# A change to a kernel

A Trainium2 kernel in Tile. Each change is traced through the code before it is run; then its result is given, and at the end why.

## The reference

~~~python
import math
import jax, jax.numpy as jnp
from jax import lax
import numpy as np
D_MODEL = 1024
BATCH = 1
SEQ = 256
DEPTH = 1
DEC_BATCH = 1
DEC_SEQ = 2048
PAST_LEN = 512
GRID_W = 64
N_HEADS = 4
HEAD_DIM = 64
V_DIM = 2 * HEAD_DIM
ATTN_WIDTH = N_HEADS * V_DIM
QK_WIDTH = N_HEADS * 2 * HEAD_DIM
N_FOUR_GROUPS = 4
FOUR_GROUP = 128
FOUR_WIDTH = N_FOUR_GROUPS * FOUR_GROUP
PROJ_WIDTH = 2 * QK_WIDTH + ATTN_WIDTH + FOUR_WIDTH
MIX_WIDTH = ATTN_WIDTH + FOUR_WIDTH
D_FF = 4 * D_MODEL
ROPE_BASE = 10000.0
ROPE_AXIS_DIM = HEAD_DIM // 2
Q_BLOCK = 128
EPS = 1e-6
kernel_name = "hybrid_diffattn_fnet_prefix_dit_step"
def rms_norm(x, g):
    xf = x.astype(jnp.float32)
    y = xf * lax.rsqrt(jnp.mean(xf * xf, axis=-1, keepdims=True) + EPS)
    return (y * g.astype(jnp.float32)).astype(x.dtype)
def adaln(cvec, w_mod, b_mod):
    m = jax.nn.silu(cvec) @ w_mod + b_mod
    return jnp.split(m[:, None, :], 6, axis=-1)
def rope_tables(n):
    rows = n // GRID_W
    row = jnp.broadcast_to(jnp.arange(rows)[:, None], (rows, GRID_W)).reshape(n).astype(jnp.float32)
    col = jnp.broadcast_to(jnp.arange(GRID_W)[None, :], (rows, GRID_W)).reshape(n).astype(jnp.float32)
    inv = ROPE_BASE ** (-jnp.arange(0, ROPE_AXIS_DIM, 2, dtype=jnp.float32) / ROPE_AXIS_DIM)
    ang_r = (row[:, None] * inv)[:, None, None, :]
    ang_c = (col[:, None] * inv)[:, None, None, :]
    return jnp.cos(ang_r), jnp.sin(ang_r), jnp.cos(ang_c), jnp.sin(ang_c)
def rotate_half_pairs(x, cos, sin):
    x1, x2 = jnp.split(x, 2, axis=-1)
    cos = cos.astype(x.dtype)
    sin = sin.astype(x.dtype)
    return jnp.concatenate([x1 * cos - x2 * sin, x2 * cos + x1 * sin], axis=-1)
def apply_axial_rope(x, tables):
    cos_r, sin_r, cos_c, sin_c = tables
    xr, xc = jnp.split(x, 2, axis=-1)
    return jnp.concatenate([rotate_half_pairs(xr, cos_r, sin_r), rotate_half_pairs(xc, cos_c, sin_c)], axis=-1)
def project(h, w_in, q_g, k_g):
    b, n, _ = h.shape
    p = h @ w_in
    q, k, v, f = jnp.split(p, [QK_WIDTH, 2 * QK_WIDTH, 2 * QK_WIDTH + ATTN_WIDTH], axis=-1)
    q = rms_norm(q.reshape(b, n, N_HEADS, 2, HEAD_DIM), q_g)
    k = rms_norm(k.reshape(b, n, N_HEADS, 2, HEAD_DIM), k_g)
    v = v.reshape(b, n, N_HEADS, V_DIM)
    f = f.reshape(b, n, N_FOUR_GROUPS, FOUR_GROUP)
    return q, k, v, f
def diff_lambda(lq1, lk1, lq2, lk2, lam_init):
    l1 = jnp.exp(jnp.sum(lq1.astype(jnp.float32) * lk1.astype(jnp.float32)))
    l2 = jnp.exp(jnp.sum(lq2.astype(jnp.float32) * lk2.astype(jnp.float32)))
    return l1 - l2 + lam_init
def diff_attention(q, k, v, lam):
    b, nq, h, _, dh = q.shape
    nblk = nq // Q_BLOCK
    scale = 1.0 / math.sqrt(dh)
    qb = q.reshape(b, nblk, Q_BLOCK, h, 2, dh).transpose(1, 0, 2, 3, 4, 5)
    def one_block(qblk):
        s = jnp.einsum('bqhmd,bkhmd->bhmqk', qblk, k).astype(jnp.float32) * scale
        p = jax.nn.softmax(s, axis=-1)
        a = p[:, :, 0] - lam * p[:, :, 1]
        return jnp.einsum('bhqk,bkhe->bqhe', a.astype(v.dtype), v)
    o = lax.map(one_block, qb)
    return o.transpose(1, 0, 2, 3, 4).reshape(b, nq, h, V_DIM)
def fourier_mix(f, w_four):
    b, n, _, _ = f.shape
    spec = jnp.fft.fft2(f.astype(jnp.float32), axes=(1, 3), norm='ortho').real.astype(f.dtype)
    return jnp.einsum('bngc,gce->bnge', spec, w_four).reshape(b, n, FOUR_WIDTH)
def merge(attn, four, subln_g, lam_init, w_out):
    b, n = attn.shape[:2]
    a = rms_norm(attn, subln_g) * (1.0 - lam_init)
    return jnp.concatenate([a.reshape(b, n, ATTN_WIDTH), four], axis=-1) @ w_out
def sq_relu_mlp(h, w1, w2):
    return jnp.square(jax.nn.relu(h @ w1)) @ w2
def setup_inputs(seed: int = 0) -> dict:
    key = jax.random.key(seed)
    ks = jax.random.split(key, 24)
    f32 = jnp.float32
    nrm = lambda k, shape, s: (jax.random.normal(k, shape, f32) * s)
    return {
        'x_prompt': nrm(ks[0], (BATCH, SEQ, D_MODEL), 1.0),
        'x_sample': nrm(ks[1], (DEC_BATCH, DEC_SEQ, D_MODEL), 1.0),
        'c': nrm(ks[2], (DEC_BATCH, D_MODEL), 1.0),
        'cache_k': nrm(ks[3], (DEC_BATCH, DEPTH, PAST_LEN, N_HEADS, 2, HEAD_DIM), 1.0),
        'cache_v': nrm(ks[4], (DEC_BATCH, DEPTH, PAST_LEN, N_HEADS, V_DIM), 1.0),
        'c_ctx': nrm(ks[5], (D_MODEL,), 1.0),
        'w_mod': nrm(ks[6], (DEPTH, D_MODEL, 6 * D_MODEL), 0.5 * D_MODEL ** -0.5),
        'b_mod': nrm(ks[7], (DEPTH, 6 * D_MODEL), 0.02),
        'norm1_g': 1.0 + nrm(ks[8], (DEPTH, D_MODEL), 0.02),
        'w_in': nrm(ks[9], (DEPTH, D_MODEL, PROJ_WIDTH), D_MODEL ** -0.5),
        'q_norm_g': 1.0 + nrm(ks[10], (DEPTH, HEAD_DIM), 0.02),
        'k_norm_g': 1.0 + nrm(ks[11], (DEPTH, HEAD_DIM), 0.02),
        'lambda_q1': nrm(ks[12], (DEPTH, HEAD_DIM), 0.1),
        'lambda_k1': nrm(ks[13], (DEPTH, HEAD_DIM), 0.1),
        'lambda_q2': nrm(ks[14], (DEPTH, HEAD_DIM), 0.1),
        'lambda_k2': nrm(ks[15], (DEPTH, HEAD_DIM), 0.1),
        'subln_g': 1.0 + nrm(ks[16], (DEPTH, V_DIM), 0.02),
        'w_four': nrm(ks[17], (DEPTH, N_FOUR_GROUPS, FOUR_GROUP, FOUR_GROUP), FOUR_GROUP ** -0.5),
        'w_out': nrm(ks[18], (DEPTH, MIX_WIDTH, D_MODEL), MIX_WIDTH ** -0.5),
        'norm2_g': 1.0 + nrm(ks[19], (DEPTH, D_MODEL), 0.02),
        'w1': nrm(ks[20], (DEPTH, D_MODEL, D_FF), D_MODEL ** -0.5),
        'w2': nrm(ks[21], (DEPTH, D_FF, D_MODEL), D_FF ** -0.5),
    }
def reference(x_prompt, x_sample, c, cache_k, cache_v, c_ctx, w_mod, b_mod, norm1_g, w_in,
              q_norm_g, k_norm_g, lambda_q1, lambda_k1, lambda_q2, lambda_k2, subln_g,
              w_four, w_out, norm2_g, w1, w2):
    xp = x_prompt
    xs = x_sample
    tables = rope_tables(xs.shape[1])
    new_k, new_v = [], []
    for l in range(DEPTH):
        lam_init = 0.8 - 0.6 * math.exp(-0.3 * l)
        lam = diff_lambda(lambda_q1[l], lambda_k1[l], lambda_q2[l], lambda_k2[l], lam_init)
        sh1, sc1, g1, sh2, sc2, g2 = adaln(c_ctx[None, :], w_mod[l], b_mod[l])
        h = rms_norm(xp, norm1_g[l]) * (1 + sc1) + sh1
        q, k, v, f = project(h, w_in[l], q_norm_g[l], k_norm_g[l])
        attn = diff_attention(q, k, v, lam)
        mix = merge(attn, fourier_mix(f, w_four[l]), subln_g[l], lam_init, w_out[l])
        xp = xp + g1 * mix
        h = rms_norm(xp, norm2_g[l]) * (1 + sc2) + sh2
        xp = xp + g2 * sq_relu_mlp(h, w1[l], w2[l])
        new_k.append(k)
        new_v.append(v)
        sh1, sc1, g1, sh2, sc2, g2 = adaln(c, w_mod[l], b_mod[l])
        h = rms_norm(xs, norm1_g[l]) * (1 + sc1) + sh1
        q, k, v, f = project(h, w_in[l], q_norm_g[l], k_norm_g[l])
        q = apply_axial_rope(q, tables)
        k = apply_axial_rope(k, tables)
        k_all = jnp.concatenate([cache_k[:, l].astype(k.dtype), k], axis=1)
        v_all = jnp.concatenate([cache_v[:, l].astype(v.dtype), v], axis=1)
        attn = diff_attention(q, k_all, v_all, lam)
        mix = merge(attn, fourier_mix(f, w_four[l]), subln_g[l], lam_init, w_out[l])
        xs = xs + g1 * mix
        h = rms_norm(xs, norm2_g[l]) * (1 + sc2) + sh2
        xs = xs + g2 * sq_relu_mlp(h, w1[l], w2[l])
    new_cache_k = jnp.stack(new_k, axis=1)
    new_cache_v = jnp.stack(new_v, axis=1)
    return (xp, xs, new_cache_k, new_cache_v)
_drawn_inputs = setup_inputs
def setup_inputs(seed=0):
    import zlib
    import numpy as np
    out = dict(_drawn_inputs(seed))
    spreads = {}
    factors = {'cache_k': 4.783,
     'cache_v': 4.024,
     'norm1_g': 3.117,
     'q_norm_g': 8.0,
     'k_norm_g': 2.759,
     'lambda_q1': 8.0,
     'lambda_k1': 3.667,
     'lambda_q2': 64.0,
     'lambda_k2': 8.0,
     'subln_g': 23.943,
     'norm2_g': 6.17}
    for name, (base, spread) in spreads.items():
        noise = np.random.default_rng([zlib.crc32(name.encode()), seed]).standard_normal(out[name].shape)
        drawn = base * np.exp(spread * noise) if base else spread * noise
        out[name] = __import__('jax').numpy.asarray(drawn.astype(out[name].dtype))
    for name, factor in factors.items():
        out[name] = (out[name] * factor).astype(out[name].dtype)
    return out
~~~

## The kernel

This version passes the check below. Parts that the changes do not touch are left out, as marked.

~~~python
import math
from contextlib import ExitStack
import numpy as np
import concourse.bass as bass
import concourse.tile as tile
from concourse import mybir
from concourse.masks import make_identity
F32 = mybir.dt.float32
F32R = mybir.dt.float32r
AF = mybir.ActivationFunctionType
ALU = mybir.AluOpType
AX = mybir.AxisListType
# ... lines 13 to 16 left out
KD = D // P
# ... lines 18 to 31 left out
def body(tc, a, out):
    nc = tc.nc
    ctx = ExitStack()
    with ctx:
# ... lines 36 to 66 left out
        nlam = cst("nlam", [P, 1])
# ... lines 68 to 98 left out
        def setup_gains(pool, lq):
# ... lines 100 to 107 left out
            nc.vector.tensor_reduce(ls, lq[:, 0:2, :], axis=AX.X, op=ALU.add)
            nc.scalar.activation(ls, ls, AF.Exp)
            nc.vector.tensor_sub(nlam, ls[:, 1:2], ls[:, 0:1])
            nc.vector.tensor_scalar_add(nlam, nlam, -LAM_INIT)
# ... lines 112 to 130 left out
        def mod_group_v(t2, pps, gi, w):
            pm = pps.tile([P, 4, 2], F32, tag="pm", name=f"pm{gi}")
            for s in range(2):
                acc = t2(f"macc{gi}_{s}")
                for k in range(KD):
# ... lines 136 to 138 left out
                    else:
                        nc.vector.scalar_tensor_tensor(acc, wk, sc, acc, op0=ALU.mult, op1=ALU.add)
# ... lines 141 to 153 left out
        def norm(pool, xt, nm, dst=None):
# ... lines 155 to 157 left out
            nc.vector.tensor_scalar(ss, ss, 1.0 / D, EPS, op0=ALU.mult, op1=ALU.add)
# ... lines 159 to 174 left out
        with ExitStack() as c1:
# ... lines 176 to 203 left out
            def squares(i, m, single=False):
# ... lines 205 to 209 left out
                nc.vector.tensor_reduce(ss[:, m * 8:m * 8 + 8], sq.rearrange("p (g d) -> p g d", d=64), axis=AX.X, op=ALU.add)
                c = slice(m * 8, m * 8 + 8) if single else slice(0, 16)
                if m == 1 or single:
                    nc.vector.tensor_scalar(ss[:, c], ss[:, c], 1.0 / 64, EPS, op0=ALU.mult, op1=ALU.add)
# ... lines 214 to 344 left out
            with tc.manual_schedule():
                with tc.tile_pool(name="p0r", bufs=3) as rows, tc.tile_pool(name="p0m", bufs=KD - 3, side="right") as more:
# ... lines 347 to 360 left out
                    for k in range(KD):
                        for gi in range(3):
                            nc.tensor.matmul(pr[gi][0:2, :], cols[:, k:k + 9:8], wm[k][:, gi * 512:gi * 512 + 512], start=(k == 0), stop=(k == KD - 1))
                        for s in range(2):
# ... lines 365 to 367 left out
                            else:
                                nc.vector.scalar_tensor_tensor(acc[s], wk, sc, acc[s], op0=ALU.mult, op1=ALU.add)
# ... lines 370 to 375 left out
                with tc.tile_pool(name="p0h", bufs=6, reuse_waits="tile") as halves:
# ... lines 377 to 399 left out
                    def h_mod(dst, pt, k, eng):
                        sc, sh = scale1[:, k, 1:2], modc[:, k, 1:2]
                        if eng is nc.vector:
                            nc.vector.tensor_scalar(dst, pt[:, k % 4, :], sc, sh, op0=ALU.mult, op1=ALU.add)
# ... lines 404 to 557 left out
        with ExitStack() as c2:
# ... lines 559 to 641 left out
            with tc.manual_schedule():
# ... lines 643 to 651 left out
                nc.gpsimd.tensor_scalar(kn[:, 0:1], ident[:, 0:1], -1.0, 0.0, op0=ALU.mult, op1=ALU.add)
# ... lines 653 to 658 left out
                def group_parts(h):
# ... lines 660 to 664 left out
                    nc.gpsimd.tensor_scalar(r[:, :, 2, :], f32(r[:, :, 1, :]), -1.0, 0.0, op0=ALU.mult, op1=ALU.add)
                    nc.gpsimd.tensor_scalar(l[:, :, 2, :], f32(l[:, :, 1, :]), -1.0, 0.0, op0=ALU.mult, op1=ALU.add)
# ... lines 667 to 722 left out
        with ExitStack() as c3_:
# ... lines 724 to 756 left out
            class Group:
# ... lines 758 to 810 left out
                def combine(self, j):
                    nk, tot = self.hd.nk, self.tot[j]
                    nc.vector.tensor_reduce(tot[:, 0:2], self.sm[j][:, :, 0:self.hd.nbk], axis=AX.X, op=ALU.add)
                    nc.vector.reciprocal(tot[:, 2:3], tot[:, 1:2])
                    (nc.vector if j and self.vcomb else nc.gpsimd).tensor_scalar(tot[:, 3:4], tot[:, 0:1], tot[:, 2:3], nlam, op0=ALU.mult, op1=ALU.mult)
                    nc.gpsimd.tensor_scalar(self.s0e[:, j:j + 1], tot[:, 0:1], tot[:, 0:1], EPS, op0=ALU.mult, op1=ALU.mult)
                    if j and self.vcomb:
                        return
                    for x in range(2):
# ... lines 820 to 824 left out
                        nc.gpsimd.tensor_scalar(p, p, tot[:, 3:4], 0.0, op0=ALU.mult, op1=ALU.add)
                        nc.gpsimd.tensor_add(d, d, p)
                def piece(self, b):
                    x = int(b * 512 >= PCUT)
                    d = self.p0[1][:, b * 512:b * 512 + 512]
                    nc.vector.scalar_tensor_tensor(d, self.p1[1, x][:, b * 512 - x * PCUT:b * 512 - x * PCUT + 512],
                                                   self.tot[1][:, 3:4], d, op0=ALU.mult, op1=ALU.add)
# ... lines 832 to 879 left out
                def o5(self):
                    nc.vector.scalar_tensor_tensor(self.oss[:, 0:2], self.oss[:, 0:2], 1.0 / P, self.s0e, op0=ALU.mult, op1=ALU.add)
                    pow_mhalf(self.oss[:, 2:4], self.oss[:, 0:2], 2)
                def o6(self):
                    for j in range(2):
                        c = slice(j * P, j * P + P)
                        nc.gpsimd.tensor_scalar(self.o[:, c], self.o[:, c], self.oss[:, 2 + j:3 + j], 0.0, op0=ALU.mult, op1=ALU.add)
                        (nc.gpsimd if self.end else nc.sync).dma_start(att[self.hd.tok0 + self.g * 2 + j][:, self.hd.hc], self.o[:, c])
            ev, GR = [], []
            def add(t, fn, *args):
# ... lines 890 to 908 left out
            for h in range(H):
                hd = Head(0, h)
                base = h * 32 * T
                add(base - 18 * T + 0.7 if h else -3.04 * T, hd.load_k)
                add(base - 14 * T + 0.7 if h else 0.9 * T, hd.load_v)
                for g in range(hd.ng):
                    gr = Group(hd, g)
                    GR.append(gr)
                    add(base - 3 * T if base else -3.03 * T, gr.qload)
                    for st in range(4):
                        j, m = divmod(st, 2)
                        t0 = base + st * T
                        for b in range(hd.nbk):
                            add(t0 + (SC["f"][m][b] - 1) * T, gr.fill, j, m, b)
                            add(t0 + (SC["r"][m][b] - 1) * T, gr.rowmax, j, m, b)
                            add(t0 + SC["e"][m][b] * T, gr.exp, j, m, b)
                        add(t0 + (CB[m] - 1) * T, gr.comb, j, m)
                        if m:
                            add(t0 + CC * T, gr.combine, j)
                    for n, kb in enumerate(range(0, hd.nkt, 2)):
                        w = base + (AVS + (0, 0, 1, 1, 1, 2, 2, 3, 3, 3)[n]) * T
                        add(w + PV["tr"][n] * T, gr.tr, kb)
                        add(w + PV["ah"][n] * T, gr.ah, kb)
                        if kb not in FULL:
                            add(w + PV["al"][n] * T, gr.al, kb)
                        add(w + PV["mu"][n] * T, gr.mul, kb)
                    w = base + (AVS + 5) * T
                    for n, fn in enumerate((gr.o1, gr.o2, gr.o3, gr.o4, gr.o5, gr.o6)):
                        if gr.last and n > 2:
                            LASTO.append(fn)
                        else:
                            add(w + (OT[1] + 0.05 if gr.last and n == 2 else OT[n]) * T, fn)
                    base += 4 * T
            add(base - 16 * T, load_wout)
# ... lines 943 to 1024 left out
        LEFT = {1: "a11", 2: "a12", 3: "s4", 4: "a22", 5: "s1", 6: "s2", 7: "s3"}
# ... lines 1026 to 1052 left out
        def w_ahead():
# ... lines 1054 to 1056 left out
            nc.vector.tensor_add(R["s1"], R["a21"], R["a22"])
            nc.vector.tensor_sub(R["s2"], R["s1"], R["a11"])
# ... lines 1059 to 1076 left out
        NTH = NT // P // 2
        seq = [i + s * NTH for i in (2, 3, 4, 5, 0, 1, 6, 7, 8) for s in range(2)]
        LAST = seq[-1]
        fss = cst("fss", [P, 4])
        with ExitStack() as c4, ExitStack() as c4x, ExitStack() as c4w:
# ... lines 1082 to 1093 left out
            def w_split(hf, k0=0, k1=KD):
                c = slice(hf * 512, hf * 512 + 512)
                wh, wl = WO[hf]
                for k in range(k0, k1):
                    nc.scalar.copy(wh[k], WOUT[k][:, c])
                    nc.vector.tensor_sub(wl[k], WOUT[k][:, c], f32(wh[k]))
            def x_load(i):
                src = a["x_prompt"][0][i * P:i * P + P] if i < 2 else a["x_sample"][0][i * P - NP:i * P - NP + P]
                if i == LAST:
                    XT[i] = [f32(ms2s.tile([P, 2, 384], F32R, tag="sh", name=f"xo{i}_{hf}", bufs=2)).rearrange("p a b -> p (a b)")[:, 0:512]
                             for hf in range(2)]
                    for hf in range(2):
                        nc.sync.dma_start(XT[i][hf], src[:, hf * 512:hf * 512 + 512])
                else:
                    XT[i] = tx.tile([P, D], F32, tag="x", name=f"xo{i}", bufs=3)
                    nc.sync.dma_start(XT[i], src)
            def mix_load(i):
                mT = tx.tile([P, 8, P], F32, tag="mT", name=f"mT{i}")
                nc.sync.dma_start(mT[:, 4:8, :], four[:, i * P:i * P + P].rearrange("(k p) t -> p k t", p=P))
                am = tx.tile([P, 512], F32, tag="am", name=f"am{i}")
                nc.sync.dma_start(am, att[i])
                M[i] = am, mT
            def mix(i, rest=False):
                am, mT = M[i]
                pm = pp.tile([P, 4, P], F32, tag="pm", name=f"pmx{i}", bufs=1)
                for k in range(4):
                    nc.tensor.transpose(pm[:, k, :], am[:, k * P:k * P + P], ident)
                nc.scalar.activation(mT[:, 0:4, :], pm, AF.Copy, scale=cols[:, 96:97])
                if rest:
                    m_split(i, 0)
                    return
                mh = tm.tile([P, KD, P], F32R, tag="mh", name=f"mh{i}")
                ml = tm.tile([P, KD, P], F32R, tag="ml", name=f"ml{i}")
                nc.vector.tensor_copy(mh, mT)
                nc.vector.tensor_sub(ml, mT, f32(mh))
                M[i] = mh, ml
            def m_split(i, k):
                mT = M[i][1]
                if i not in MS:
                    MS[i] = [tm.tile([P, KD, P], F32R, tag=f"m{x}", name=f"m{x}{i}") for x in "hl"]
                mh, ml = MS[i]
                nc.vector.tensor_copy(mh[:, k:k + 4, :], mT[:, k:k + 4, :])
                nc.vector.tensor_sub(ml[:, k:k + 4, :], mT[:, k:k + 4, :], f32(mh[:, k:k + 4, :]))
            def x_half(i, hf):
                return XT[i][hf] if i == LAST else XT[i][:, hf * 512:hf * 512 + 512]
            def out_mm(i, hf, ks=range(KD), first=True, last=True):
                mh, ml = MS.get(i) or M[i]
                if first:
                    PS[i, hf] = pp.tile([P, 512], F32, tag="po", name=f"po4_{i}_{hf}", bufs=3)
                po = PS[i, hf]
                wh, wl = WO[hf]
                for n, k in enumerate(ks):
                    mm3(po, mh[:, k, :], ml[:, k, :], wh[k], wl[k], first and not n, last and n == len(ks) - 1)
            def out_post(i, hf):
                s = 1 if i < 2 else 0
                gt = t4.tile([P, 512], F32, tag="gt", name=f"gt{i}_{hf}")
                nc.vector.tensor_mul(gt, PS.pop((i, hf)), g1[s][:, hf * 512:hf * 512 + 512])
                nc.vector.tensor_add(x_half(i, hf), x_half(i, hf), gt)
            def x_store(i):
                if i == LAST:
                    for hf in range(2):
                        nc.sync.dma_start(xnew[i][:, hf * 512:hf * 512 + 512], XT[i][hf])
                else:
                    nc.sync.dma_start(xnew[i], XT[i])
            def x_norm(i):
                XN[i] = tg.tile([P, D], F32, tag="xn", name=f"xn{i}")
                norm(t4, XT[i], f"b{i}", XN[i])
            def finish(i):
                s = 1 if i < 2 else 0
                HT[i] = mod_T(t4, pp, XN.pop(i), scale2, 24, s, f"b{i}", bufs=4)
                t = i % NTH
                b, c = t // 3, slice(t % 3 * P, t % 3 * P + P)
                if i < NTH:
                    if t == NTH - 1:
                        for p, k in ((1, 0), (2, 4)):
                            nc.sync.dma_start(hop[p][b][:, :, c], HT[i][:, k:k + 4, :])
                    return
                ha, hb = HT.pop(t), HT.pop(i)
                b11, b21, b12, b22 = ha[:, 0:4, :], ha[:, 4:8, :], hb[:, 0:4, :], hb[:, 4:8, :]
                T = [t4.tile([P, 4, P], F32, tag="ht", name=f"ht{n}_{t}", bufs=6) for n in range(4)]
                nc.gpsimd.tensor_sub(T[0], b12, b11)
                nc.gpsimd.tensor_sub(T[1], b22, T[0])
                nc.gpsimd.tensor_sub(T[2], b22, b12)
                nc.gpsimd.tensor_sub(T[3], T[1], b21)
                for p, src in ((1, b11), (6, T[1]), (2, b21), (7, T[2]), (5, T[0]), (4, T[3]), (3, b22)):
                    nc.sync.dma_start(hop[p][b][:, :, c], src)
            class Prompt:
                def __init__(self, h):
                    self.h, self.nm, self.p, self.S = h, f"p{h}", [None] * 2, [None] * 2
                def load(self):
                    h, nm = self.h, self.nm
                    kv = ms1.tile([P, 1536], F32R, tag="hr", name=f"kv{nm}", bufs=3)
                    self.K = [kv[:, m * 256:m * 256 + 256] for m in range(2)]
                    self.V = kv[:, 512:1024].rearrange("p (t x e) -> p t x e", t=2, x=2)
                    self.Q = [ms1.tile([P, 2, 256], F32R, tag="raw", name=f"q{nm}_{x}", bufs=8) for x in range(2)]
                    self.t = t4.tile([P, 26], F32, tag="pst", name=f"st{nm}")
                    for x in range(2):
                        nc.sync.dma_start(f32(self.Q[x]), qd[1][h, 0][:, x])
                    for m in range(2):
                        nc.sync.dma_start(f32(self.K[m]), kd[1][h, m])
                    nc.sync.dma_start(f32(self.V), vd[1][h])
                def bank(self, j):
                    return pp.tile([P, 512], F32, tag=("pr", "pg")[j], name=f"S{self.nm}_{j}", bufs=1)
                def scores(self):
                    for j in range(2):
                        S = self.S[j] = self.S[j] or self.bank(j)
                        for m in range(2):
                            for x in range(2):
                                nc.tensor.matmul(S[:, m * 256:m * 256 + 256], self.Q[x][:, m, j * P:j * P + P], self.K[m],
                                                 start=(x == 0), stop=(x == 1))
                def weights(self):
                    for j in range(2):
                        t = self.t[:, j * 10:j * 10 + 10]
                        S, p = self.S[j], ms2s.tile([P, 768], F32, tag="sl", name=f"pp{self.nm}_{j}", bufs=2)
                        self.p[j] = p
                        nc.vector.tensor_reduce(t[:, 0:2], S.rearrange("p (m k) -> p m k", m=2), axis=AX.X, op=ALU.max, negate=True)
                        for m in range(2):
# ... lines 1211 to 1224 stand in the diff
                    nc.scalar.copy(self.A[0], pt)
                    nc.vector.tensor_sub(self.A[1], pt, f32(self.A[0]))
                def mul(self):
                    po = pp.tile([P, 512], F32, tag="po", name=f"po{self.nm}", bufs=3)
                    for t in range(2):
                        c = slice(t * 256, t * 256 + 256)
                        mm3(po[:, 0:256], self.V[:, t, 0, :], self.V[:, t, 1, :], self.A[0][:, c], self.A[1][:, c], not t, bool(t))
                    self.o = ms2s.tile([P, 768], F32, tag="sh", name=f"o{self.nm}", bufs=2)
                    nc.scalar.copy(self.o[:, 0:256], po[:, 0:256])
                def out(self):
                    po, o, t = pp.tile([P, 512], F32, tag="pg", name=f"oo{self.nm}", bufs=1), self.o[:, 256:512], self.t
                    for j in range(2):
                        nc.tensor.transpose(po[:, j * P:j * P + P], self.o[:, j * P:j * P + P], ident)
                    nc.vector.tensor_copy(o, po[:, 0:256])
                    for j in range(2):
                        nc.scalar.activation(self.o[:, 512:512 + P], o[:, j * P:j * P + P], AF.Square, accum_out=t[:, 22 + j:23 + j])
                    nc.vector.scalar_tensor_tensor(t[:, 22:24], t[:, 22:24], 1.0 / P, t[:, 20:22], op0=ALU.mult, op1=ALU.add)
                    pow_mhalf(t[:, 24:26], t[:, 22:24], 2)
                    for j in range(2):
                        nc.gpsimd.tensor_scalar(o[:, j * P:j * P + P], o[:, j * P:j * P + P], t[:, 24 + j:25 + j], 0.0, op0=ALU.mult, op1=ALU.add)
                        nc.sync.dma_start(att[j][:, self.h * P:self.h * P + P], o[:, j * P:j * P + P])
            def prompt(slot):
                for h, gp in enumerate(PR):
                    k = slot - 2 - 2 * h
                    if k == 3:
                        gp.out()
                    elif k == 2:
                        gp.mul()
                    elif k == 1:
                        gp.tr()
                        if h < H - 2:
                            PR[h + 2].load()
                    elif k == 0:
                        gp.scores()
                        gp.weights()
            with tc.manual_schedule():
                N4 = len(seq)
                s0, s1, s2 = seq[:3]
                mix_load(s0)
                mix_load(s1)
                x_load(s0)
# ... lines 1266 to 1282 stand in the diff
                ms1 = ctx.enter_context(tc.tile_pool(name="m_s1", bufs=2, side="right"))
                ms2s = ctx.enter_context(tc.tile_pool(name="m_s2s", bufs=2, side="right", reuse_waits="tile"))
                mix_load(s2)
                x_load(s2)
                for h in range(2):
                    PR[h].load()
                out_mm(s1, 1)
                prompt(0)
                out_post(s0, 1)
                out_mm(s0, 0)
                prompt(1)
                mk_gate(pp, g1[0], 16, 0, (0,))
                out_post(s1, 1)
                mix(s2)
                out_post(s0, 0)
                x_store(s0)
                x_norm(s0)
                mix_load(seq[3])
                x_load(seq[3])
                out_mm(s1, 0)
                prompt(2)
                out_post(s1, 0)
                x_store(s1)
                x_norm(s1)
# ... lines 1307 to 1318 stand in the diff
                        c4w.close()
                        c4x.close()
                        ms2 = ctx.enter_context(tc.tile_pool(name="m_s2", bufs=2, side="right", reuse_waits="tile"))
                        c5r = ExitStack()
                        hpa = c5r.enter_context(tc.tile_pool(name="m_ha", bufs=1, side="right", reuse_waits="tile"))
                    out_post(i, 0)
# ... lines 1325 to 1332 stand in the diff
                    if n == N4 - 1:
                        mlp_ahead(2)
# ... lines 1335 to 1340 stand in the diff
                        h_load(0, ORDER[n - N4 + 6])
                    if n == N4 - 3:
                        w_ahead()
                        w_load(1)
        with c5r, ExitStack() as c5:
            hp.update((p, c5.enter_context(tc.tile_pool(name=f"m_h{p}", bufs=1, reuse_waits="tile"))) for p in (3, 4, 5, 2, 7))
            t5 = c5.enter_context(tc.tile_pool(name="m_t", bufs=2, reuse_waits="tile"))
            pp = c5.enter_context(tc.tile_pool(name="m_p", bufs=2, space=PSUM, reuse_waits="tile"))
            PSB, U, G = {}, {}, {}
            def w_add(q, n):
                R = RAW[q]
                x, y, f = (("a21", "a22", nc.vector.tensor_add), ("s1", "a11", nc.vector.tensor_sub),
                           ("a11", "a21", nc.vector.tensor_sub), ("a12", "s2", nc.vector.tensor_sub))[n]
                t = t5.tile([P, 512], F32, tag=f"ws{n}", name=f"ws{n}_{q}", bufs=1)
                f(t, R[x], R[y])
                R[f"s{n + 1}"] = t
            TS = {}
            def ts_load(k):
                TS[k] = ms1.tile([P, 4, 384], F32, tag="hr", name=f"ts{k}", bufs=3).rearrange("p a b -> p (a b)").rearrange("p (n c) -> p n c", n=3)
                nc.sync.dma_start(TS[k][:, 0:2, :], w2s[:, 0, k, :].rearrange("p (n c) -> p n c", n=2))
                nc.sync.dma_start(TS[k][:, 2, :], w2s[:, 1, k, 512:1024])
            def ts_sum(k):
                b = [TS[k][:, n, :] for n in range(3)]
                nc.vector.tensor_sub(b[0], b[1], b[0])
                nc.vector.tensor_sub(b[1], b[2], b[1])
                nc.vector.tensor_sub(b[2], b[2], b[0])
            def mms(q, p):
                b = q // NF
                bank = {1: "A", 2: "A", 6: "B", 7: "B", 5: "C", 3: "C", 4: "D"}[p]
                first = p in (1, 6, 5, 4)
                if first:
                    PSB[q, bank] = pp.tile([P, 384], F32, tag=f"p{bank}", name=f"p{bank}{q}")
                ps = PSB[q, bank]
                (wh, wl), (hh, hl) = WO5[wset(q), p], HO[b, p]
                for k in range(4):
                    c = slice(k * P, k * P + P)
                    nc.tensor.matmul(ps, wh[:, c], hh[:, k, :], start=first and k == 0, stop=False, skip_group_check=True)
                    nc.tensor.matmul(ps, wh[:, c], hl[:, k, :], start=False, stop=False, skip_group_check=True)
                    nc.tensor.matmul(ps, wl[:, c], hh[:, k, :], start=False, stop=k == 3, skip_group_check=True)
                return ps
            SQ = []
            def squares():
                for q, nm, z in SQ:
                    g = t5.tile([P, 384], F32, tag=f"g{nm}", name=f"g{nm}_{q}")
                    nc.scalar.activation(g, z, AF.Relu)
                    nc.scalar.activation(g, g, AF.Square)
                    G[q, nm] = g
                SQ.clear()
            def post(q, p, ps):
                def new(nm):
                    U[q, nm] = t5.tile([P, 384], F32, tag=f"u{nm}", name=f"u{nm}_{q}")
                    return U[q, nm]
                if p == 1:
                    nc.scalar.copy(new("s"), ps)
                elif p == 6:
                    nc.vector.tensor_add(new("2"), ps, U[q, "s"])
                elif p == 2:
                    SQ.append((q, "11", ps))
                elif p == 7:
                    nc.vector.tensor_add(new("3"), ps, U[q, "s"])
                else:
                    z = new("z")
                    if p == 4:
                        nc.vector.tensor_sub(z, U[q, "3"], ps)
                    else:
                        nc.vector.tensor_add(z, ps, U[q, "3" if p == 5 else "2"])
                    SQ.append((q, {5: "22", 4: "21", 3: "12"}[p], z))
            def g_add(q, n):
                g11, g12, g21, g22 = (G[q, x] for x in ("11", "12", "21", "22"))
                t = t5.tile([P, 384], F32, tag="gs", name=f"gs{n}_{q}", bufs=4)
                if n == 0:
                    nc.gpsimd.tensor_add(t, g12, g22)
                elif n == 1:
                    nc.gpsimd.tensor_sub(t, G[q, 0], g11)
                elif n == 2:
                    nc.gpsimd.tensor_sub(t, g11, g12)
                else:
                    nc.gpsimd.tensor_sub(t, g21, G[q, 1])
                G[q, n] = t
            def g_stores(q, n):
# ... lines 1421 to 1426 left out
            def fin_norm():
# ... lines 1428 to 1432 left out
                nc.vector.tensor_scalar(fss[:, 2:3], fss[:, 2:3], 1.0 / D, EPS, op0=ALU.mult, op1=ALU.add)
# ... lines 1434 to 1542 left out
        with ExitStack() as c6:
# ... lines 1544 to 1550 left out
            def x_load(i, b):
                for j in range(3):
                    tg = target(PO[i], 3 * b + j)
                    if tg:
                        X[j] = t6.tile([P, 512], F32, tag="x", name=f"x{i}_{b}_{j}", bufs=4)
                        nc.sync.dma_start(X[j], xnew[tg[0]][:, tg[1] * 512:tg[1] * 512 + 512])
# ... lines 1557 to 1597 left out
            with tc.manual_schedule():
                pend, NM, loaded, KS = None, 7 * 24, 4, []
                for i in range(7):
                    for b in range(3):
                        ps = [pp.tile([P, 512], F32, tag="ps", name=f"ps{i}_{b}_{j}", bufs=6) for j in range(3)]
                        for k in range(16):
# ... lines 1604 to 1618 left out
                            if k == 12 and (i, b) != (6, 2):
                                x_load(i, b)
                            if (i, b, k) == (6, 2, 6):
                                x_load(i, b)
# ... lines 1623 to 1703 left out
~~~

## The check

Each version is built for the chip and then run in the instruction-level simulator with its race detector on. The run must end, and the outputs must be finite and agree with the reference within bounds. A version can fail by a data race, a semaphore race, a deadlock, NaN or inf, wrong values, a read of memory that it has not written, or a refusal by the build. The simulator fills memory that was never written with NaN and refuses most reads of bytes that still belong to an earlier tile. Tile gives a tile its slot at its first write; tiles of one tag take their slots in the order in which the code first writes them, while other ready work may be reordered; a deadlock over slots is found when the kernel is built.

## Change 1, to the kernel above

~~~diff
--- before.py
+++ after.py
@@ -1211,14 +1211,13 @@
                             nc.scalar.activation(p[:, m * 256:m * 256 + 256], S[:, m * 256:m * 256 + 256], AF.Exp, bias=t[:, m:m + 1],
                                                  accum_out=t[:, 2 + m:3 + m])
                         nc.vector.reciprocal(t[:, 4:5], t[:, 3:4])
-                        nc.gpsimd.tensor_scalar(t[:, 5:6], t[:, 2:3], t[:, 4:5], nlam, op0=ALU.mult, op1=ALU.mult)
+                        nc.vector.tensor_scalar(t[:, 5:6], t[:, 2:3], t[:, 4:5], nlam, op0=ALU.mult, op1=ALU.mult)
+                        nc.vector.scalar_tensor_tensor(p[:, 0:256], p[:, 256:512], t[:, 5:6], p[:, 0:256], op0=ALU.mult, op1=ALU.add)
                         nc.gpsimd.tensor_scalar(self.t[:, 20 + j:21 + j], t[:, 2:3], t[:, 2:3], EPS, op0=ALU.mult, op1=ALU.mult)
-                        nc.gpsimd.tensor_scalar(p[:, 256:512], p[:, 256:512], t[:, 5:6], 0.0, op0=ALU.mult, op1=ALU.add)
-                        nc.gpsimd.tensor_add(p[:, 0:256], p[:, 0:256], p[:, 256:512])
                 def tr(self):
                     pt = pp.tile([P, 512], F32, tag="pr", name=f"pt{self.nm}", bufs=1)
-                    for t in range(2):
-                        for j in range(2):
+                    for j in range(2):
+                        for t in range(2):
                             c = (t * 2 + j) * P
                             nc.tensor.transpose(pt[:, c:c + P], self.p[j][:, t * P:t * P + P], ident)
                     self.A = [ms1.tile([P, 512], F32R, tag="raw", name=f"a{x}{self.nm}", bufs=8) for x in "hl"]
@@ -1266,17 +1265,17 @@
                 x_load(s1)
                 PR = [Prompt(h) for h in range(H)]
                 PR[0].S[0] = PR[0].bank(0)
+                w_split(1, 4, 7)
                 m_split(s0, 4)
-                w_split(1, 4, 6)
                 out_mm(s0, 1, (4, 5), True, False)
-                w_split(1, 6, 8)
+                w_split(1, 7, 8)
                 mix(s0, True)
                 out_mm(s0, 1, (6, 7), False, False)
                 w_split(1, 0, 4)
                 out_mm(s0, 1, range(4), False, True)
+                mix(s1)
                 for fn in LASTO:
                     fn()
-                mix(s1)
                 mk_gate(pp, g1[0], 16, 0, (1,))
                 w_split(0)
                 kv_even.close()
@@ -1307,12 +1306,11 @@
                 finish(s0)
                 for n, i in enumerate(seq[2:], 2):
                     out_mm(i, 0)
-                    prompt(2 * n - 1)
                     if n == 7:
                         mk_gate(pp, g1[1], 16, 1)
                     if n < N4 - 1:
                         mix(seq[n + 1])
-                    if n < N4 - 2:
+                    if n < N4 - 2 and n != 6:
                         mix_load(seq[n + 2])
                         x_load(seq[n + 2])
                     if n == N4 - 1:
@@ -1325,8 +1323,11 @@
                     if n == N4 - 1:
                         mlp_ahead(0)
                     finish(seq[n - 1])
+                    prompt(2 * n - 1)
+                    if n == 6:
+                        mix_load(seq[n + 2])
+                        x_load(seq[n + 2])
                     out_mm(i, 1)
-                    prompt(2 * n)
                     if n == N4 - 1:
                         mlp_ahead(1)
                     out_post(i, 1)
@@ -1335,6 +1336,7 @@
                     x_store(i)
                     if n < N4 - 1:
                         x_norm(i)
+                    prompt(2 * n)
                     if n == N4 - 7:
                         w_load(0)
                     if n in (N4 - 6, N4 - 5, N4 - 4):
~~~

### Trace

1. The hunks, in order.
 - `weights`: `t[:, 5:6]` moves from GpSimd to VectorE. The two GpSimd steps on `p` become one `scalar_tensor_tensor` on VectorE. The `t[:, 20+j]` write stays on GpSimd. Memory: tile `st`, and `pp` (tag `sl`, bufs 2).
 - `tr`: the `j` and `t` loops are swapped. Memory: PSUM tag `pr`.
 - Preamble: the `w_split(1, …)` ranges become 4–7, 7–8, 0–4, the first one ahead of `m_split(s0, 4)`, and `mix(s1)` goes ahead of `LASTO`. Tags `pm`, `mh`, `ml`; `WO[1]`.
 - Loop: `prompt(2n-1)` moves after `finish(seq[n-1])`. At n = 6 `mix_load`/`x_load` of `seq[8]` move after that prompt. `prompt(2n)` moves after `x_norm(i)`. Tags `pr`, `pg`, `po`, `raw`, `hr`, `pst`, `sl`, `sh`, `mT`, `am`, `x`; DRAM `att`.

2. Arithmetic in `weights`. The old code did `p1 = p1*t5 + 0`, then `p0 = p0 + p1`. The new one is `scalar_tensor_tensor(p[:, 0:256], p[:, 256:512], t[:, 5:6], p[:, 0:256], mult, add)`, which gives p1*t5 + p0. `nlam` holds exp2 − exp1 − LAM_INIT = −lam, so the sign stays. `t[:, 5:6]` is s0 * (1/s1) * nlam as before. `p[:, 256:512]` is no longer scaled in place; its possible later reader is `tr`, which takes `self.p[j][:, t * P:t * P + P]` for t = 0, 1, that is columns 0–255 only. Values agree up to rounding.

3. Legality of these operands. `p` is [128, 768] F32 in SBUF, and `t` is a slice of [128, 26] F32. The two pointer scalars of the `tensor_scalar`, `t[:, 4:5]` and `nlam`, are both fp32; the Trainium skill (VectorE scalar operands) asks that two [P, 1] scalars share a dtype, which they do. Both tensor inputs of the fused instruction start at partition 0, so the different-quadrant hang does not apply. The output is exactly the address range of in1, not shifted, and `tensor_tensor`-style ops with two tensor inputs have no 2-port split; each element is overwritten after its own read. `piece` in the passing code has the same operand arrangement on F32 tiles.

4. Ordering in `weights`. Could the fused instruction read a stale `t[:, 5:6]`? The skill's VectorE page warns that DRAIN alone does not make a same-engine read-after-write safe. These are tile accesses under `tc.manual_schedule()`, with no critical section around them, so the framework's tracked dependencies supply the wait: writer `t[:, 5:6]`, reader next line. The removed GpSimd writes of `p` carried the waits Exp(ACT)→GpSimd and GpSimd→PE. Their replacements are Exp→VectorE and VectorE→PE, on the same tile `p`. GpSimd still reads `t[:, 2:3]` and writes column 20+j; VectorE writes columns 4 and 5 of the j block (j = 0: 4, 5; j = 1: 14, 15). The bytes are disjoint. `out` reads `t[:, 20:22]` at k = 3, with that GpSimd producer intact.

5. `tr`. Columns c = (t*2+j)*128: the old order was 0, 128, 256, 384; the new one is 0, 256, 128, 384. Each transpose writes its own 128 columns once, and 4 × 128 fp32 fills one 2 KiB bank. Does a later transpose clearing `has_written` harm an earlier block? Clearing touches bits, not data, and nothing accumulates here. `A[0]` and `A[1]` read the whole `pt` after all four.

6. Preamble, `WO[1]`. `out_mm(s0, 1, (4, 5))` needs wh/wl 4, 5, written by `w_split(1, 4, 7)`, and `mh[:, 4:8]` from `m_split(s0, 4)`, still before it. `out_mm(…, (6, 7))` needs 6 (first call) and 7 (`w_split(1, 7, 8)`), plus m k = 4..7. `range(4)` needs `w_split(1, 0, 4)` and `mix(s0, True)`. All eight k are covered once. The allocation lines of `WO` are left out.

7. `mix(s1)` before `LASTO`. seq = [2, 11, 3, 12, 4, 13, 5, 14, 0, 9, 1, 10, 6, 15, 7, 16, 8, 17], from 2304/128/2 = 9 tiles per half. Thus s1 = 11. Does `mix(11)` need something `LASTO` produces? `LASTO` receives only functions of a group with `gr.last`; o6 stores `att[tok0 + g*2 + j]`, the last pair for the sample, 16 and 17. `att[11]` belongs to an earlier group, and `mix_load(s1)` had been issued ahead of `LASTO` already. `pm` has bufs 1: `mix(s0)` releases it at its ACT copy, ahead of `mix(s1)`. `mh`/`ml` for s1 come after s0's, in the order of before; s0's are needed until `out_mm(s0, 0)`, later than `mix(s1)` in both versions, so a second slot was already required. Bodies of o3–o4 are left out.

8. Prompt slots. k = slot − 2 − 2h: scores/weights at 2+2h, tr at 3+2h, mul at 4+2h, out at 5+2h. The call order 2, 3, 4, … is unchanged. n = 2: slots 3 (tr0, load2), 4 (mul0, scores1). n = 3: slot 5 (out0, tr1, load3), slot 6 (mul1, scores2). n = 6: slot 11 (out3), slot 12 nothing. From n = 7 all are empty, so the pool closes and w/h loads at n ≥ 11 meet no moved prompt work.

9. `pr`/`pg` (one buffer each). `pr`: S_h0, pt_h, S_{h+1}0; each is read before the next write. `pg`: S_h1 at 2+2h, read by weights there, then oo_{h−1} at 3+2h, copied out at once. `mk_gate(pp, g1[1], 16, 1)` at n = 7 follows out3 in n = 6 whichever tag it uses.

10. `po` (three). In trip n the new order is out_mm(i,0), post(i,0), out_mm(i,1), post(i,1), mul, scalar copy. No more than one is pending between a writer and its reader, fewer than formerly. No circular wait.

11. `raw` (8): Q0 2, Q1 2, A0 2, Q2 2 fill it at slot 3. A1 at slot 5 takes Q0's (scores0 done), Q3 at slot 5 and A2 at slot 7 find the slots of A0 and Q1 free (mul0 and scores1, slot 4), A3 at slot 9 finds those of A1 and Q2 free (mul1 and scores2, slot 6). `hr` (3): kv3 at slot 5 takes kv0's, last read at slot 4. `sl`: the two pp tiles of h+1 follow tr(h). `sh`: o_h is finished at slot 5+2h, before mul(h+1) at 6+2h.

12. The `att` hazard. `mix_load(seq[8])` reads tile 0, whose last 128 columns come from out3 at slot 11. With `prompt(11)` moved later in n = 6, would the load at its old place run ahead of the store? `n < N4 - 2 and n != 6` skips that place, and `if n == 6:` issues it right after `prompt(2 * n - 1)` = `prompt(11)`. The write precedes the read in program order. Tile 1 = seq[10] loads at n = 8.

13. Readers of the moved loads. `mix(seq[8])` runs at n = 7, and `XT[0]` is first used by out_post at n = 8. `am`/`mT` of seq[7] were consumed by `mix(seq[7])` earlier in n = 6. The `x` tag (3) holds seq[6], seq[7] and reuses seq[5]'s slot, stored and normalised at the end of n = 5. For other n nothing is skipped: n = 2..15 loads 4..17.

14. Weighing. No step found a fault. The riskiest new access is the read of `att[0]` at n = 6, closed by `if n == 6: mix_load(seq[n + 2])` directly after `prompt(11)`. What stays open is the hidden PSUM use of `LASTO` and the `WO` allocation. The forecast is that the version passes.

Verdict before the run: it passes the check (chance of passing: 87 in 100).

### Result

The version passed the check. It also gave the right result on a Trainium2 chip.

## Why change 1 passed

A near version produced NaN or inf:

~~~text
NonfiniteError: att0_72 has 16384 nan elements, 25%
~~~

From that version to this one:

~~~diff
--- before.py
+++ after.py
@@ -1311,5 +1311,5 @@
                     if n < N4 - 1:
                         mix(seq[n + 1])
-                    if n < N4 - 2 and n != N4 - 4:
+                    if n < N4 - 2 and n != 6:
                         mix_load(seq[n + 2])
                         x_load(seq[n + 2])
@@ -1325,5 +1325,5 @@
                     finish(seq[n - 1])
                     prompt(2 * n - 1)
-                    if n == N4 - 4:
+                    if n == 6:
                         mix_load(seq[n + 2])
                         x_load(seq[n + 2])
~~~

The place most easily broken is the DRAM tile `att[0]`. `seq[8]` is 0, so the loads for `seq[n + 2]` at n = 6 run `nc.sync.dma_start(am, att[0])`. The last head's columns 384 to 511 of that tile come from `out` of h = 3, at slot 2 + 6 + 3 = 11, which is `prompt(2 * n - 1)` in that same trip. The old kernel called `prompt(2 * n - 1)` right after `out_mm(i, 0)`, ahead of `mix_load`. The change moves it behind `finish(seq[n - 1])`, so a load left in place would precede the store in program order. `n != 6` skips it there, and `if n == 6:` issues it directly after the prompt; the read then has an earlier write to depend on.

The near version exempts n = N4 - 4 = 14 instead, so at n = 6 `att[0]` is loaded too early. Its message fits: 16384 NaN elements are 128 × 128, 25% of a 128 × 512 tile, one head's share of `att0`. The message names the tile but not the load, which is the likely reader. The rule, that a tile read must follow its write in program order, follows from the code and the check's NaN fill. `att[1]` is `seq[10]`, loaded at n = 8, after slot 11 in both versions.

The trace in hindsight. The forecast was right. Step 12 decided it: it found that `att[0]` needs out3 at slot 11 and quoted the two lines that order the load behind it; step 13 closed the readers. Recounted: N4 = 18, `seq[8]` = 0, slot 11 is n = 6, and n = 2..15 load `seq[4]` to `seq[17]`. Step 7 rested partly on unprinted code (`gr.last`, the body of `o4`), step 6 on the `WO` allocation, and step 3 on the tile types behind `piece`. The pass settles these for the simulator, and the correct chip run shows the result holds there too.

To carry over. When a call that stores a DRAM tile moves later in a pipelined loop, work out for each trip which tile the loads between its old and new place read, and check that any load needing that store moves behind it in the right trip.
